# A change to a kernel

A Trainium2 kernel in Tile. Each change is traced through the code before it is run; then its result is given, and at the end why.

## The inputs

From the reference program:

~~~python
D_MODEL = 1024
BATCH = 1
SEQ = 2048
DEPTH = 2
GRID_W = 64
CTX_LEN = 256
N_EVEN = (DEPTH + 1) // 2
N_ODD = DEPTH // 2
NORM_EPS = 1e-6
SSD_WIDTH = D_MODEL
SSD_HEAD_DIM = 64
SSD_HEADS = SSD_WIDTH // SSD_HEAD_DIM
SSD_GROUPS = 4
SSD_STATE = 128
SSD_CONV = 5
SSD_CHUNK = 128
CONV_CH = SSD_WIDTH + 2 * SSD_GROUPS * SSD_STATE
S5_WIDTH = D_MODEL // 2
S5_GROUP = 16
S5_GROUPS = S5_WIDTH // S5_GROUP
S5_STATE = 64
DT_MIN = 1e-3
DT_MAX = 1e-1
EVEN_CUTS = [SSD_WIDTH, SSD_WIDTH + CONV_CH, SSD_WIDTH + CONV_CH + 2 * SSD_HEADS,
             SSD_WIDTH + CONV_CH + 2 * SSD_HEADS + S5_WIDTH]
EVEN_IN = EVEN_CUTS[-1] + S5_WIDTH
EVEN_OUT = SSD_WIDTH + S5_WIDTH
ATTN_HEAD_DIM = 64
ATTN_Q_HEADS = D_MODEL // ATTN_HEAD_DIM
ATTN_KV_HEADS = 4
ATTN_Q_BLOCK = 128
Q_W = ATTN_Q_HEADS * ATTN_HEAD_DIM
KV_W = ATTN_KV_HEADS * ATTN_HEAD_DIM
ODD_CUTS = [Q_W, Q_W + KV_W, Q_W + 2 * KV_W]
ODD_IN = 2 * Q_W + 2 * KV_W
ROPE_PAIRS = ATTN_HEAD_DIM // 4
ROPE_THETA = 10000.0
~~~

The reference program's inputs, by name, type and shape:

~~~text
x: float32 [1, 2048, 1024]
c: float32 [1, 1024]
ctx: float32 [1, 256, 1024]
c_ctx: float32 [1024]
ada_w: float32 [2, 1024, 3072]
ada_b: float32 [2, 3072]
ev_w_in: float32 [1, 1024, 4128]
ev_conv_w: float32 [1, 2048, 5]
ev_conv_b: float32 [1, 2048]
ev_dt_bias: float32 [1, 2, 16]
ev_a_log: float32 [1, 2, 16]
ev_d_ssd: float32 [1, 16]
ev_ssd_norm: float32 [1, 1024]
ev_lam_re: float32 [1, 2, 32, 64]
ev_lam_im: float32 [1, 2, 32, 64]
ev_log_step: float32 [1, 2, 32]
ev_b_re: float32 [1, 32, 64, 16]
ev_b_im: float32 [1, 32, 64, 16]
ev_c_re: float32 [1, 2, 32, 16, 64]
ev_c_im: float32 [1, 2, 32, 16, 64]
ev_d_s5: float32 [1, 512]
ev_glu_w: float32 [1, 512, 512]
ev_glu_b: float32 [1, 512]
ev_w_out: float32 [1, 1536, 1024]
od_w_in: float32 [1, 1024, 2560]
od_q_gain: float32 [1, 64]
od_k_gain: float32 [1, 64]
od_w_out: float32 [1, 1024, 1024]
final_gain: float32 [1024]
~~~

## The kernel

This version passes the check below. Parts that the changes do not touch are left out, as marked.

~~~python
import math
from contextlib import ExitStack
import concourse.bass as bass
import concourse.tile as tile
from concourse import mybir
from concourse._compat import with_exitstack
from concourse.masks import make_identity
F32 = mybir.dt.float32
F32R = mybir.dt.float32r
F16 = mybir.dt.float16
BF16 = mybir.dt.bfloat16
AF = mybir.ActivationFunctionType
# ... lines 13 to 16 left out
P = 128
DM = 1024
KC = DM // P
T = 2304
# ... lines 21 to 25 left out
        self.ctx, self.tc, self.nc, self.I, self.S = ctx, tc, tc.nc, I, S
def sub_lo(eng, lo, full, hi):
    eng.tensor_tensor(out=lo, in0=full, in1=hi.bitcast(F32), op=ALU.subtract)
def mm3(nc, ps, ah, al, bh, bl, n, first=True, last=True):
    for k in range(n):
        nc.tensor.matmul(ps, ah(k), bh(k), start=first and k == 0, stop=False)
        nc.tensor.matmul(ps, ah(k), bl(k), start=False, stop=False)
        nc.tensor.matmul(ps, al(k), bh(k), start=False, stop=last and k == n - 1)
def rms_rstd(E, pool, x, width, tag, junk):
    nc = E.nc
    ss = pool.tile([P, 1], F32, tag=tag + "s", name=tag + "s")
    nc.scalar.activation(out=junk, in_=x, func=AF.Square, accum_out=ss)
    r = pool.tile([P, 1], F32, tag=tag + "r", name=tag + "r")
    nc.gpsimd.tensor_scalar(out=r, in0=ss, scalar1=1.0 / width, scalar2=EPS, op0=ALU.mult, op1=ALU.add)
    nc.gpsimd.tensor_tensor(out=r, in0=r, in1=E.mhalf, op=ALU.pow)
    return r
# ... lines 42 to 46 left out
def modulation(E, parts, width, pool, wps, bufs=2, psbufs=1, ahead=None, bank=None):
    nc, I, S = E.nc, E.I, E.S
    jobs = [dict(layer=l, c=c, col=col) for l, c0, c1, col in parts for c in range(c0, c1, width)]
    n = width // P
    def fetch(j):
        J = jobs[j]
        J["w"] = pool.tile([P, KC, width], F32, tag="adaw", name="adaw", bufs=bufs)
        b, o = divmod(J["c"], 512)
        for ks in (slice(0, KC // 2), slice(KC // 2, KC)):
# ... lines 56 to 63 left out
    def rows(J):
        J["m"] = pool.tile([2, width], F32, tag="modr", name="modr")
        nc.scalar.activation(out=J["m"], in_=J["ps"][0:2, :width], func=AF.Copy)
        c = J["c"] - 2 * DM
        if c >= 0:
            nc.sync.dma_start(out=S["gate"][J["layer"], :, c:c + width], in_=J["m"])
    def turn(J):
        if J["c"] < 2 * DM:
            J["pt"] = wps.tile([P, 4, 2], F32, tag="modt", name="modt", bufs=1)
            for k in range(n):
                nc.tensor.transpose(J["pt"][:, k, :], J["m"][:, k * P:(k + 1) * P], E.ident[0:2, 0:2])
    def store(J):
        if J["c"] < 2 * DM:
            a, k0 = divmod(J["c"] // P, KC)
            nc.vector.tensor_scalar(out=J["col"][:, a, k0:k0 + n], in0=J["pt"][:, :n], scalar1=float(a), scalar2=None,
# ... lines 79 to 89 left out
def late_modulation(E, pool, wps, bank):
    return modulation(E, [(0, 2 * DM, 3 * DM, None), (1, 0, 3 * DM, E.col1)], 256, pool, wps, bank=bank)
def even_projections(E, last):
    nc, I, S, tc = E.nc, E.I, E.S, E.tc
    v, gp = nc.vector, nc.gpsimd
    NT = T // P
    with ExitStack() as ctx:
# ... lines 97 to 103 left out
        tps = ctx.enter_context(tc.tile_pool(name="ev_tp", bufs=3, space=PSUM, reuse_waits="tile"))
# ... lines 105 to 112 left out
        def split(blk):
            wh = wpool.tile([P, KC, P], F32R, tag="wh", name="wh", bufs=4)
            wl = wpool.tile([P, KC, P], F32R, tag="wl", name="wl", bufs=4)
            for h, r in enumerate(raw.pop(blk)):
                ks = slice(h * KC // 2, (h + 1) * KC // 2)
                nc.scalar.activation(out=wh[:, ks], in_=r, func=AF.Copy)
# ... lines 119 to 131 left out
        def to_natural(pool, src, dst, t0, n, c0):
# ... lines 133 to 136 left out
            o = pool.tile([P, 512], F32, tag="nat", name="nat")
# ... lines 138 to 141 left out
        with tc.tile_pool(name="ev_st", bufs=2, reuse_waits="tile") as st:
            X = {}
            def load(ti, queue=nc.sync):
                x = st.tile([P, DM], F32, tag="x", name="x", bufs=3)
# ... lines 146 to 148 left out
            def norm(ti):
                x = X[ti]
                r = rms_rstd(E, st, x, DM, "nx", st.tile([P, 512], F32, tag="nat", name="junk").bitcast(BF16))
                v.tensor_scalar(out=x, in0=x, scalar1=r, scalar2=None, op0=ALU.mult)
            def transposed(ti, q):
                i, t = where[ti]
                s = 1 if i == 0 else 0
                tk = slice(t * P, (t + 1) * P)
                x = X[ti]
                ks = slice(4 * q, 4 * q + 4)
                pt = tps.tile([P, 512], F32, tag="tp", name="tp")
                for k in range(4):
                    nc.tensor.transpose(pt[:, k * P:(k + 1) * P], x[:, (4 * q + k) * P:(4 * q + k + 1) * P], E.ident)
                a = st.tile([P, 4, P], F32, tag="a", name="a")
                for k in range(4):
                    kk = 4 * q + k
                    nc.scalar.activation(out=a[:, k], in_=pt[:, k * P:(k + 1) * P], func=AF.Identity,
# ... lines 166 to 178 left out
            def prepare(n):
                nonlocal ready
                for _ in range(n):
                    if ready < 2 * NT:
                        ti, q = divmod(ready, 2)
# ... lines 184 to 190 left out
            for i, (t0, n) in enumerate(TB):
                for blk in range(4):
# ... lines 193 to 200 left out
                    o = st.tile([P, 512], F32, tag="act", name="act")
                    nc.scalar.activation(out=o[:, :n], in_=ps[:, :n], func=AF.Copy)
                    nc.sync.dma_start(out=S["uT"][blk * P:(blk + 1) * P, t0:t0 + n], in_=o[:, :n])
                    later.append(lambda o=o, t0=t0, n=n, blk=blk: to_natural(st, o, S["un"], t0, n, blk * P))
# ... lines 205 to 211 left out
        def halo(r, n, prev):
            if prev is None:
# ... lines 214 to 234 left out
        def time_step_weights():
# ... lines 236 to 238 left out
            nc.scalar.activation(out=w[0], in_=dr, func=AF.Copy)
# ... lines 240 to 242 left out
        for cb in range(16):
            w = W.pop(cb + 4)
            prev = None
            for i, (t0, n) in enumerate(TB):
# ... lines 247 to 255 left out
                nc.scalar.activation(out=r[:, 2:2 + n], in_=ps[:, :n], func=AF.Copy)
# ... lines 257 to 263 left out
        for i in (2, 1, 0, 4, 3):
# ... lines 265 to 267 left out
            o = cpool.tile([P, 512], F32, tag="act", name="act", bufs=4) if i != 3 else last
# ... lines 269 to 271 left out
    return lambda: nc.sync.dma_start(out=S["dtT"][:, TB[3][0]:TB[3][0] + TB[3][1]], in_=last[0:32])
NCH = T // P
BORDER = [1, 0] + list(range(NCH - 1, 1, -1))
def ssd_prepare(E, sp, bank):
    nc, I, S = E.nc, E.I, E.S
# ... lines 277 to 336 left out
    v.tensor_tensor(out=fl(q), in0=fl(x), in1=fl(lnd), op=ALU.subtract)
# ... lines 338 to 340 left out
    for d in range(2):
# ... lines 342 to 345 left out
        pt = bank()[:, :W1]
        nc.tensor.matmul(pt, ones[:, 2], f1(la), start=True, stop=True)
        yield
        v.tensor_tensor(out=f1(q), in0=pt, in1=f1(x), op=ALU.subtract)
        nc.scalar.activation(out=f1(e), in_=pt, func=AF.Exp)
# ... lines 351 to 353 left out
    v.tensor_tensor(out=fl(lnd), in0=fl(lnd), in1=fl(x), op=ALU.subtract)
# ... lines 355 to 374 left out
    def tile(self, i, shape, dt, name):
        return self.pool.tile(shape, dt, tag=f"g{i}", name=name)
# ... lines 377 to 385 left out
def gate_weights(nc, slots, engines, dst, src, c0):
# ... lines 387 to 394 left out
    for k in range(0, n, 2):
        hi, lo = [w[k // 2] for w in dst]
        fetch(k + 2)
        raw = raws.pop(0)
        nc.scalar.activation(out=hi, in_=raw, func=AF.Copy)
        sub_lo(engines[k // 2 % len(engines)], lo, raw, hi)
# ... lines 401 to 403 left out
def ssd(E, keep, slots):
    nc, I, S, tc = E.nc, E.I, E.S, E.tc
    v, gp = nc.vector, nc.gpsimd
    NBK = 256
    hv = lambda t: t.rearrange("p (h q) -> p h q", q=64)
    with ExitStack() as outer:
# ... lines 410 to 423 left out
        def split_chunk(a, c):
            nc.scalar.activation(out=AH[:, c % 2], in_=a, func=AF.Copy)
# ... lines 426 to 437 left out
        def load_decays(h, pool):
            c, j = divmod(h, 2)
# ... lines 440 to 447 left out
        def mask(h, d):
            c, j = divmod(h, 2)
# ... lines 450 to 453 left out
        def decays(h, d, i0=0, i1=8):
            c, j = divmod(h, 2)
# ... lines 456 to 458 left out
        def both(h):
            c, j = divmod(h, 2)
# ... lines 461 to 467 left out
        def decay(d, c, sin):
            s = xq.tile([P, 1024], F32, tag="s", name="s")
            if sin is not None:
# ... lines 471 to 473 left out
        def state(psum, b, xw, s, first, j):
            ps = psum.tile([P, 512], F32, tag="st", name="st")
# ... lines 476 to 479 left out
            sl = slice(j * 512, (j + 1) * 512)
            if first:
# ... lines 482 to 484 left out
        with ExitStack() as ctx:
            wp = ctx.enter_context(tc.tile_pool(name="sg_w", bufs=1, reuse_waits="tile"))
            sp = ctx.enter_context(tc.tile_pool(name="sg_s", bufs=1, reuse_waits="tile"))
# ... lines 488 to 490 left out
            tps = ctx.enter_context(tc.tile_pool(name="sg_t", bufs=2, space=PSUM, reuse_waits="tile"))
            sps = ctx.enter_context(tc.tile_pool(name="sg_p", bufs=2, space=PSUM, reuse_waits="tile"))
# ... lines 493 to 499 left out
            def load_s5(n):
                tb = slice(n * NBK, (n + 1) * NBK)
# ... lines 502 to 512 left out
            NB_ = T // NBK
            ORDER = list(reversed(range(NB_)))
# ... lines 515 to 525 left out
            def gate_unit(n, o, gT):
                ps = mps.tile([P, 512], F32, tag="mm", name="mm")
                os_ = slice(o * P, (o + 1) * P)
# ... lines 529 to 533 left out
            def activate(n):
# ... lines 535 to 539 left out
                for q in range(2):
                    pt = tps.tile([P, 512], F32, tag="tp", name="tp")
                    for k in range(2):
                        for t in range(2):
                            nc.tensor.transpose(pt[:, (2 * k + t) * P:(2 * k + t + 1) * P],
                                                YT[n][t][:, (2 * q + k) * P:(2 * q + k + 1) * P], E.ident)
                    for k in range(2):
                        kk = 2 * q + k
                        v.scalar_tensor_tensor(out=uT[:, kk], in0=uT[:, kk], scalar=cols[:, kk:kk + 1],
                                               in1=pt[:, k * NBK:(k + 1) * NBK], op0=ALU.mult, op1=ALU.add)
                    ks = slice(2 * q, 2 * q + 2)
# ... lines 551 to 561 left out
                for x, t, r, ks in ge:
                    v.scalar_tensor_tensor(out=x, in0=t, scalar=1.0, in1=x, op0=ALU.add, op1=ALU.mult)
                    nc.scalar.activation(out=yh[:, ks], in_=uT[:, ks], func=AF.Copy)
                    sub_lo(v, yl[:, ks], uT[:, ks], yh[:, ks])
                    yield
            def glu_unit(n, o, gT, out_):
                yh, yl = GLU[n]
                ps = mps.tile([P, 512], F32, tag="mm", name="glu")
                os_ = slice(o * P, (o + 1) * P)
# ... lines 571 to 590 left out
            def sweep_step():
# ... lines 592 to 596 left out
                for j in range(2):
                    state(sps, b, xw, s, sb[0] is None, j)
# ... lines 599 to 631 left out
            for i, n in enumerate(ORDER):
                ahead = lambda j: ORDER[i + j] if i + j < NB_ else None
                gT = sp.tile([P, 4, NBK], F32, tag="gT", name="gT")
                act = activate(n)
                pre = ahead_steps() if i == NB_ - 1 else iter(())
                if i:
                    next(act)
                    if ahead(1) is not None:
                        load_s5(ahead(1))
                for o in range(4):
# ... lines 642 to 655 left out
                    if 2 < i < NB_ - 1 and o == 0:
# ... lines 657 to 660 left out
                if ahead(1) is not None:
                    split_block(ahead(1))
                if ahead(2) is not None:
# ... lines 664 to 677 left out
        with ExitStack() as ctx:
# ... lines 679 to 682 left out
            psum = ctx.enter_context(tc.tile_pool(name="so_p", bufs=2, space=PSUM, reuse_waits="tile"))
# ... lines 684 to 697 left out
            def norm(c):
                C[c]["r"] = rms_rstd(E, yz, C[c]["y"], DM, "yr", C[c]["z"])
# ... lines 700 to 708 left out
            def weights(h):
                c, j = divmod(h, 2)
# ... lines 711 to 734 left out
            def across(c, j, sf):
                D = C[c]
                for d, st in ((0, sf), (1, D["sb"])):
                    if st is None:
                        continue
                    po = psum.tile([P, 512], F32, tag="yo", name="yo")
                    for gg in range(2):
                        g = 2 * j + gg
                        nc.tensor.matmul(po[:, gg * 256:(gg + 1) * 256], D["cT"][:, g], st[:, g * 256:(g + 1) * 256],
# ... lines 744 to 768 left out
            for h in range(NH + 1):
                c, j = divmod(h, 2)
# ... lines 771 to 782 left out
                for u in {NH - 3: (h, h + 1), NH - 2: (h + 1,)}.get(h, (h,)):
                    if 2 < u < NH and h < NH - 1:
                        z_unit(*divmod(u, 2))
# ... lines 786 to 791 left out
                for t in TY.pop(h - 1, ()):
                    cc, jj = divmod(h - 1, 2)
# ... lines 794 to 808 left out
                if live:
                    pd = inner(c, j)
                    if c + 1 < NCH:
                        state(stp, C[c]["b"], C[c]["xw"], SF[c + 1], SF[c] is None, j)
# ... lines 813 to 828 left out
NK = T // 16
# ... lines 830 to 854 left out
def cmul(eng, outr, outi, ar, ai, br, bi, t0, t1):
# ... lines 856 to 860 left out
    tt(out=outr, in0=outr, in1=t0, op=ALU.subtract)
# ... lines 862 to 871 left out
def s5_parameters(E):
    nc, I, S, tc = E.nc, E.I, E.S, E.tc
    v = nc.vector
    with tc.tile_pool(name="s5p", bufs=1, reuse_waits="tile") as sp:
# ... lines 876 to 878 left out
        lr, li, st, ph, r, q = mk("lr"), mk("li"), mk("st"), mk("ph"), mk("r"), mk("q")
        nc.sync.dma_start(out=lr, in_=I["lam_re"])
        nc.sync.dma_start(out=li, in_=I["lam_im"])
        nc.sync.dma_start(out=st, in_=I["log_step"])
# ... lines 883 to 890 left out
        exp_accurate(nc, sp, st, st, [P, NG])
        v.tensor_tensor(out=ph, in0=li, in1=st, op=ALU.mult)
        v.tensor_tensor(out=st, in0=lr, in1=st, op=ALU.mult)
        exp_accurate(nc, sp, st, st, [P, NG])
# ... lines 895 to 902 left out
        sn, cs = mk("sn"), mk("cs")
        nc.scalar.activation(out=sn, in_=r, func=AF.Sin)
        nc.scalar.activation(out=cs, in_=r, func=AF.Sin, scale=0.5)
        v.tensor_tensor(out=cs, in0=cs, in1=cs, op=ALU.mult)
        v.tensor_scalar(out=cs, in0=cs, scalar1=-2.0, scalar2=1.0, op0=ALU.mult, op1=ALU.add)
        ar, ai = PWr[:, 1], PWi[:, 1]
        v.tensor_tensor(out=ar, in0=st, in1=cs, op=ALU.mult)
        v.tensor_tensor(out=ai, in0=st, in1=sn, op=ALU.mult)
# ... lines 911 to 922 left out
        v.tensor_tensor(out=f_i, in0=t0, in1=t1, op=ALU.subtract)
# ... lines 924 to 934 left out
        F, B = slice(0, 64), slice(64, P)
        for w, pb, pc in ((PWr, R["PBr"], R["PCr"]), (PWi, R["PBi"], R["PCi"])):
            v.tensor_copy(pb[F], w[F, 0:16][:, ::-1])
            v.tensor_copy(pb[B], w[B, 0:16])
            v.tensor_copy(pc[F], w[F, 0:17][:, ::-1])
# ... lines 940 to 947 left out
def s5(E, finish, slots):
    nc, I, S, tc = E.nc, E.I, E.S, E.tc
    NB = NG // 8
    F, B = slice(0, 64), slice(64, P)
    v, gp = nc.vector, nc.gpsimd
    with ExitStack() as ctx:
        pp = ctx.enter_context(tc.tile_pool(name="s5par", bufs=1, reuse_waits="tile"))
        RT = pp.tile([P, sum(w for _, w in S5R[2:])], F32, tag="RT", name="RT")
        R = s5_views(RT, S5R[2:])
        uT = pp.tile([P, NG, 2, NK], F32, tag="s5uT", name="s5uT")
        V = pp.tile([P, NK + 1, 2, NG], F32, tag="s5V", name="s5V")
        ctx.enter_context(tc.manual_schedule())
        def ctable(pr, pi, xr, xi, n, conj, o_r, o_i, tile_, engines):
# ... lines 961 to 969 left out
            er.tensor_tensor(out=o_r, in0=o_r, in1=t, op=ALU.add if conj else ALU.subtract)
# ... lines 971 to 973 left out
            ei.tensor_tensor(out=o_i, in0=o_i, in1=t2, op=ALU.subtract if conj else ALU.add)
        with tc.tile_pool(name="s5a", bufs=2, reuse_waits="tile") as sa, tc.tile_pool(name="s5b", bufs=3, space=PSUM, reuse_waits="tile") as bps:
            first = sum(w for _, w in S5R[:4])
            R0 = sa.tile([P, first], F32, tag="R0", name="R0", bufs=1)
            nc.sync.dma_start(out=R0, in_=S["s5r"][:, :first])
            R0 = s5_views(R0, S5R[:4])
            U, US, BM, UV = {}, {}, {}, {}
            def load_u(bt):
                if bt < NB:
                    c0 = P * bt
                    U[bt] = [sa.tile([n, 16, P], F32, tag="u" + c, name="u" + c) for c, n in (("l", P), ("c", KCTX))]
                    for t, rows in zip(U[bt], (slice(NCTX, None), slice(0, NCTX))):
                        nc.sync.dma_start(out=t, in_=S["un"][rows, c0:c0 + P].rearrange("(k s) c -> k s c", s=16))
            def by_group(bt):
                if bt < NB:
                    US[bt] = []
                    for c, t in zip("lc", U.pop(bt)):
                        w = sa.tile([t.shape[0], 8, 16, 16], F32, tag="us" + c, name="us" + c)
                        nc.scalar.activation(out=w, in_=t.rearrange("k s (g j) -> k g s j", j=16), func=AF.Copy)
                        US[bt].append(w.rearrange("k g s j -> k g (s j)"))
                        yield
            def tables_b(j, engines):
                if j < NG // 4:
                    sl = slice(4 * j, 4 * j + 4)
# ... lines 998 to 1000 left out
            def front_u(g):
                if g < NG:
                    us, gl = US[g // 8], g % 8
                    pu = bps.tile([P, 2, NK], F32, tag="pu", name="pu")
                    for sb in range(2):
                        bs = slice(sb * P, (sb + 1) * P)
                        nc.tensor.transpose(pu[:, sb, 0:KCTX], us[1][:, gl, bs], E.ident[:KCTX, :KCTX])
                        nc.tensor.transpose(pu[:, sb, KCTX:], us[0][:, gl, bs], E.ident)
                    v.tensor_copy(uT[:, g], pu)
            def front_b(g):
                if g < NG:
                    pb = bps.tile([P, 2, 2, P], F32, tag="pb", name="pb")
                    for ri, t in enumerate(BM[g // 4]):
                        for sb in range(2):
                            nc.tensor.transpose(pb[:, ri, sb], t[:, g % 4, sb * 8:sb * 8 + 8].rearrange("p s j -> p (s j)"), E.ident)
                    UV[g] = slots.tile(6 + g % 3, [P, 2, 2, P], F32, "bT")
                    nc.scalar.activation(out=UV[g], in_=pb, func=AF.Copy)
            def chunk_inputs(g):
                bT = UV.pop(g)
                pv = bps.tile([P, 2, NK], F32, tag="pv", name="pv", bufs=2)
                for ri in range(2):
                    for sb in range(2):
                        nc.tensor.matmul(pv[:, ri], bT[:, ri, sb], uT[:, g, sb], start=(sb == 0), stop=(sb == 1))
                vo = lambda a, lo, hi: V[a, lo:hi, :, g].rearrange("p k r -> p r k")
                nc.scalar.activation(out=vo(F, 1, NK + 1), in_=pv[F], func=AF.Copy)
                v.tensor_copy(vo(B, 1, KCTX + 1)[:, :, ::-1], pv[B, :, 0:KCTX])
                v.tensor_copy(vo(B, KCTX + 1, NK + 1)[:, :, ::-1], pv[B, :, KCTX:])
# ... lines 1028 to 1062 left out
        def load_tt(g, tt=None):
            if tt is None:
# ... lines 1065 to 1073 left out
        def own_chunk(g):
            py = ps.tile([P, 2, NK], F32, tag="pu", name="py")
# ... lines 1076 to 1078 left out
            nc.scalar.activation(out=uT[:, g], in_=py, func=AF.Copy)
        AHEAD = dict(zip(range(OWN0, NK - 1, 7), [*range(0, 20, 2), 17, *range(20, 28, 2)]))
        EARLY = set(AHEAD.values())
        with tc.tile_pool(name="s5s", bufs=2, reuse_waits="tile") as ss:
# ... lines 1083 to 1085 left out
            def inputs(q):
                for n, t in zip(("bbr", "bbi"), L48):
                    for a, o in ((F, 0), (B, 16), (slice(0, P), 32)):
                        nc.scalar.activation(out=t[a, :, o:o + 16], in_=R[n][a, 4 * q:4 * q + 4], func=AF.Copy)
            def tables(q):
                sl = slice(4 * q, 4 * q + 4)
# ... lines 1092 to 1094 left out
            def tables_mm(q):
                for g in (0, 2):
                    Q = ss.tile([48, 2, 272], F32, tag="Q", name="Q", bufs=2)
                    for gl in range(2):
                        pq = ps.tile([48, 272], F32, tag="pv", name="pq")
                        for ri in range(2):
                            nc.tensor.matmul(pq, L48[ri][:, g + gl], fl(CT[q][ri][:, g + gl], 0, 17), start=(ri == 0), stop=(ri == 1))
                        nc.scalar.activation(out=Q[:, gl], in_=pq, func=AF.Copy)
# ... lines 1103 to 1109 left out
            mods = late_modulation(E, ss, mps, lambda: ps.tile([P, 512], F32, tag="pb", name="modps"))
# ... lines 1111 to 1133 left out
        steps = ssd_prepare(E, ctx.enter_context(tc.tile_pool(name="ssd_p", bufs=1, reuse_waits="tile")),
                            lambda: ps.tile([P, 288], F32, tag="pv", name="prep"))
        def states(q):
            H = sy.tile([P, 2, 4, NK], F32, tag="H", name="H")
            hin = lambda a, lo, hi, ri: V[a, lo:hi, ri, 4 * q:4 * q + 4].rearrange("p k g -> p g k")
            HQ[q] = H
            for ri in range(2):
                nc.scalar.activation(out=H[F, ri], in_=hin(F, 0, NK, ri), func=AF.Copy)
# ... lines 1142 to 1144 left out
        def outputs(g):
            q, gl = divmod(g, 4)
            H = HQ[q]
            py = ps.tile([P, 2, NK], F32, tag="pu", name="py")
# ... lines 1149 to 1157 left out
            else:
                nc.scalar.activation(out=yT, in_=py, func=AF.Copy)
            return yT
        def back(g, yT):
            q, gl = divmod(g, 4)
# ... lines 1163 to 1165 left out
            po = ps.tile([P, 2, 2, P], F32, tag="pb", name="po")
# ... lines 1167 to 1169 left out
            cs = slice(gl * 16, gl * 16 + 16)
            v.tensor_copy(yl[:, :, cs][:, ::-1], po[:, 0].rearrange("p a (t i) -> p (a t) i", i=16))
            nc.scalar.activation(out=yc[:, :, cs][:, ::-1], in_=po[0:KCTX, 1].rearrange("p a (t i) -> p (a t) i", i=16), func=AF.Copy)
# ... lines 1173 to 1178 left out
        def gate_parts():
            hi, lo = E.w1
# ... lines 1181 to 1185 left out
            def split(k):
                for i, w in enumerate(E.w1):
                    w.append(slots.part(2 + 2 * k + i))
                nc.scalar.activation(out=hi[k], in_=raws[k], func=AF.Copy)
                sub_lo(gp, lo[k], raws[k], hi[k])
# ... lines 1191 to 1202 left out
        E.w1, E.a = ([], []), []
# ... lines 1204 to 1211 left out
        for g in range(NG):
# ... lines 1213 to 1228 left out
            if prev:
                back(*prev)
            prev = cur
        back(*prev)
        for _ in steps:
            pass
NQH, NKV, HD = 16, 4, 64
def split_raw(nc, eng, hi, lo, raw):
    nc.scalar.activation(out=hi, in_=raw, func=AF.Copy)
    sub_lo(eng, lo, raw, hi)
def even_output_odd_projections(E, finish, keep):
    nc, I, S, tc = E.nc, E.I, E.S, E.tc
    v, gp = nc.vector, nc.gpsimd
    NT = T // P
    with ExitStack() as ctx:
        tp = ctx.enter_context(tc.tile_pool(name="od_r", bufs=2, reuse_waits="tile"))
        sp = ctx.enter_context(tc.tile_pool(name="od_s", bufs=2, reuse_waits="tile"))
        mps = ctx.enter_context(tc.tile_pool(name="od_p", bufs=5, space=PSUM, reuse_waits="tile"))
        tps = ctx.enter_context(tc.tile_pool(name="od_t", bufs=3, space=PSUM, reuse_waits="tile"))
# ... lines 1248 to 1251 left out
        def load_e(i):
            Y[i] = sp.tile([P, DM], F32, tag="h", name="y")
# ... lines 1254 to 1259 left out
        def load_x(i):
            X[i] = xp.tile([P, DM], F32, tag="x", name="x")
            c0 = i * P - NCTX
            nc.sync.dma_start(out=X[i], in_=I["ctx"][i * P:(i + 1) * P, :] if c0 < 0 else I["x"][c0:c0 + P, :])
        def split_s5(i):
            ch, cl, o = AB[i][2:]
            nc.scalar.activation(out=ch, in_=o, func=AF.Copy)
            sub_lo(gp, cl, o, ch)
        def transpose_y(i, q):
# ... lines 1269 to 1271 left out
            pt = tps.tile([P, 512], F32, tag="tp", name="tp")
            for k in range(4):
                kk = 4 * q + k
                nc.tensor.transpose(pt[:, k * P:(k + 1) * P], Y[i][:, kk * P:(kk + 1) * P], E.ident)
            ks = slice(4 * q, 4 * q + 4)
            p4 = pt.rearrange("p (k t) -> p k t", t=P)
            nc.scalar.activation(out=AB[i][0][:, ks], in_=p4, func=AF.Copy)
# ... lines 1279 to 1298 left out
        def fetch_w(b, k, tag):
            if tag is None:
# ... lines 1301 to 1317 left out
        def split_e(j):
# ... lines 1319 to 1324 left out
            for i in range(2):
                g = cols[:, k + i:k + i + 1]
                nc.scalar.activation(out=eh[:, i], in_=raw[:, i], func=AF.Copy, scale=g)
                v.scalar_tensor_tensor(out=el[:, i], in0=raw[:, i], scalar=g, in1=eh[:, i].bitcast(F32),
                                       op0=ALU.mult, op1=ALU.subtract)
        def gains():
            for i, n in enumerate(("q_gain", "k_gain")):
# ... lines 1332 to 1334 left out
                sw = lambda a: a.rearrange("p (x y c) -> p x y c", x=2, y=2)
                gp.tensor_scalar(out=sw(gn[:, i, 1]), in0=sw(gn[:, i, 0])[:, :, ::-1], scalar1=1.0, scalar2=None, op0=ALU.mult)
# ... lines 1337 to 1342 left out
        def residual(i, c, po):
            cs = slice(c * 512, (c + 1) * 512)
            g = gate[1 if i * P < NCTX else 0]
            t = tp.tile([P, 512], F32, tag="t1", name="t", bufs=3)
            v.tensor_tensor(out=t, in0=po, in1=g[:, cs], op=ALU.mult)
            gp.tensor_tensor(out=X[i][:, cs], in0=X[i][:, cs], in1=t, op=ALU.add)
# ... lines 1349 to 1359 left out
        def rotate(ps, nh, tab, ss):
# ... lines 1361 to 1363 left out
            if tab is None:
# ... lines 1365 to 1374 left out
        def store_split(t1, nb, dh, dl, r0, c0, eng=nc.sync):
            pt = tps.tile([P, 512], F32, tag="tp", name="tp")
            for b in range(nb):
                nc.tensor.transpose(pt[:, b * P:(b + 1) * P], t1[:, b * P:(b + 1) * P], E.ident)
            w = nb * P
            hi = tp.tile([P, 512], F32R, tag="qh", name="qh", bufs=1)
            lo = tp.tile([P, 512], F32R, tag="ql", name="ql", bufs=1)
            nc.scalar.activation(out=hi[:, :w], in_=pt[:, :w], func=AF.Copy)
            sub_lo(v, lo[:, :w], pt[:, :w], hi[:, :w])
            def store():
                for d, t in ((dh, hi), (dl, lo)):
                    eng.dma_start(out=d[r0:r0 + w, c0:c0 + P].rearrange("(b p) t -> p b t", p=P),
                                  in_=t[:, :w].bitcast(F32).rearrange("p (b t) -> p b t", t=P))
            if eng is nc.sync:
# ... lines 1389 to 1392 left out
        def load(ti):
            x = sp.tile([P, DM], F32, tag="h", name="h")
            nc.sync.dma_start(out=x, in_=S["h"][ti * P:(ti + 1) * P, :])
            cs = None
            if ti * P >= NCTX:
                cs = tp.tile([P, 2, HD], F32, tag="cs", name="cs", bufs=1)
                nc.sync.dma_start(out=cs, in_=I["rope"][ti * P - NCTX:(ti + 1) * P - NCTX])
            XS[ti] = (x, cs)
        def prepare_norm(ti):
            x, cs = XS[ti]
# ... lines 1403 to 1406 left out
            r = rms_rstd(E, tp, x.rearrange("p (k c) -> p k c", c=P), DM, "hr", al)
            v.tensor_scalar(out=x, in0=x, scalar1=r, scalar2=None, op0=ALU.mult)
            AS[ti] = (ah, al)
            if cs is not None:
                tabs = tp.tile([P, 2, 2, HD], F32, tag="tabs", name="tabs")
                for i in range(2):
                    gp.tensor_tensor(out=tabs[:, i], in0=cs, in1=gn[:, i], op=ALU.mult)
                TABS[ti] = tabs
        def prepare_transpose(ti, q):
# ... lines 1416 to 1418 left out
            pt = tps.tile([P, 512], F32, tag="tp", name="tp")
            for k in range(4):
                kk = 4 * q + k
                nc.tensor.transpose(pt[:, k * P:(k + 1) * P], x[:, kk * P:(kk + 1) * P], E.ident)
            a = sp.tile([P, 4, P], F32, tag="t2", name="a")
            for k in range(4):
                kk = 4 * q + k
                v.tensor_scalar(out=a[:, k], in0=pt[:, k * P:(k + 1) * P], scalar1=E.col1[:, 1, kk, s:s + 1],
                                scalar2=E.col1[:, 0, kk, s:s + 1], op0=ALU.mult, op1=ALU.add)
            ks = slice(4 * q, 4 * q + 4)
            nc.scalar.activation(out=ah[:, ks], in_=a, func=AF.Copy)
# ... lines 1430 to 1463 left out
        for s_ in (1, 0):
            gate[s_] = ep.tile([P, DM], F32, tag=f"gate{s_}", name=f"gate{s_}")
            nc.sync.dma_start(out=gate[s_], in_=S["gate"][0, s_:s_ + 1].broadcast_to([P, DM]))
# ... lines 1467 to 1532 left out
        for ti in range(NT):
# ... lines 1534 to 1551 left out
            nc.scalar.activation(out=o, in_=ps[:, 256:512], func=AF.Copy)
# ... lines 1553 to 1573 left out
            for b in range(2):
                ps = proj(b)
                run_later(LATE)
                ss = head_norm(ps, 8)
                t1 = rotate(ps, 8, TABS[ti][:, 0], ss)
                later.append(lambda t1=t1, b=b, c0=c0, queue=queue: store_split(
                    t1, 4, S["qh"], S["ql"], b * 512, c0, queue))
                if b == 0 and ti + 1 < NT:
                    prepare_transpose(ti + 1, 0)
                if ti == FIRST:
                    for k in range(0, 4, 2):
                        split_w(4, 4 * b + k, v)
                if ti + 1 == NT:
                    next(scale, None)
            for b in range(2):
                ps = proj(3 + b)
                run_later(0 if b else LATE)
                o = tp.tile([P, 512], F32, tag="t1", name="so", bufs=3)
                nc.scalar.activation(out=o, in_=ps, func=AF.Silu)
                queue.dma_start(out=S["sg"][c0:c0 + P, b * 512:(b + 1) * 512], in_=o)
                if b == 0 and ti + 1 < NT:
                    prepare_transpose(ti + 1, 1)
# ... lines 1596 to 1604 stand in the diff
VPOOL = (0, 2)
LOGP = 12 * math.log(2.0)
NS = T // P
SBANKS = [(0, 512), (512, 512), (1024, 512), (1536, 512), (2048, 256)]
def value_scale(E, pool, spool, psum, vm):
    nc = E.nc
    v = nc.vector
    m = pool.tile([P, 2], F32, tag="vm2", name="m")
    v.tensor_reduce(out=m[:, 0:1], in_=vm[:, 0], axis=AX.X, op=ALU.max)
    v.tensor_reduce(out=m[:, 1:2], in_=vm[:, 1], axis=AX.X, op=ALU.min)
    v.scalar_tensor_tensor(out=m[:, 0:1], in0=m[:, 1:2], scalar=-1.0, in1=m[:, 0:1], op0=ALU.mult, op1=ALU.max)
    one = spool.tile([1, P], F32, tag="vo", name="one", bufs=1)
    nc.gpsimd.memset(one, 1.0)
    yield
    pt = psum.tile([P, 512], F32, tag="tp", name="vt")
    nc.tensor.transpose(pt[0:1, 0:P], m[:, 0:1], E.ident)
    mm = pool.tile([1, 4], F32, tag="vmm", name="mm")
    v.tensor_reduce(out=mm[:, 0:1], in_=pt[0:1, 0:P], axis=AX.X, op=ALU.max)
    v.tensor_scalar(out=mm[:, 0:1], in0=mm[:, 0:1], scalar1=1e-30, scalar2=1e30, op0=ALU.max, op1=ALU.min)
    i32 = mybir.dt.int32
    v.tensor_scalar(out=mm[:, 1:2].bitcast(i32), in0=mm[:, 0:1].bitcast(i32), scalar1=23, scalar2=23,
                    op0=ALU.logical_shift_right, op1=ALU.logical_shift_left)
# ... lines 1627 to 1630 left out
    pb = psum.tile([P, 512], F32, tag="tp", name="vb")
    nc.tensor.matmul(pb[:, 0:2], one, mm[:, 2:4], start=True, stop=True)
    v.tensor_copy(E.vscale, pb[:, 0:2])
def odd_attention(E, out):
    nc, I, S, tc = E.nc, E.I, E.S, E.tc
    v, gp = nc.vector, nc.gpsimd
    with ExitStack() as ctx:
        kp = ctx.enter_context(tc.tile_pool(name="at_k", bufs=2, side="right", reuse_waits="tile"))
        sp = ctx.enter_context(tc.tile_pool(name="at_l", bufs=2, reuse_waits="tile"))
        vp = ctx.enter_context(tc.tile_pool(name="at_v", bufs=1, reuse_waits="tile"))
        pp = ctx.enter_context(tc.tile_pool(name="at_x", bufs=2, reuse_waits="tile"))
        wp = ctx.enter_context(tc.tile_pool(name="at_w", bufs=1, reuse_waits="tile"))
        sps = ctx.enter_context(tc.tile_pool(name="at_s", bufs=1, space=PSUM, reuse_waits="tile"))
        tps = ctx.enter_context(tc.tile_pool(name="at_t", bufs=3, space=PSUM, reuse_waits="tile"))
        ctx.enter_context(tc.manual_schedule())
        QB, QR, SG = {}, {}, {}
        def load_q(j):
            qt, kv = divmod(j, 4)
            qc = slice(qt * P, (qt + 1) * P)
            Q = []
            for n in ("qh", "ql"):
                t = kp.tile([P, 4, P], F32R, tag=n, name=n)
                src = S[n][kv * 256:(kv + 1) * 256, qc].rearrange("(h d) t -> d h t", d=HD)
# ... lines 1654 to 1658 left out
        KS = [(kp if kv < 2 else sp).tile([P, T], F32R, tag=f"KS{kv}", name=f"KS{kv}", bufs=1) for kv in range(NKV)]
        zero = kp.tile([P, 1], F32, tag="zero", name="zero", bufs=1)
        gp.memset(zero, 0.0)
        V2 = vp.tile([P, NS, NKV, 130], F16, tag="V2", name="V2")
        gp.memset(V2[:, :, :, 64:65], 1.0)
        W = {}
        fg = sp.tile([P, DM], F32, tag="fg", name="fg", bufs=1)
        gate = sp.tile([P, DM], F32, tag="h", name="gate", bufs=1)
        def load_keys(kv):
            for i, n in enumerate(("kh", "kl")):
                nc.sync.dma_start(out=KS[kv][64 * i:64 * i + 64].bitcast(F32), in_=S[n][kv * HD:(kv + 1) * HD, :])
        RAWV = vp.tile([P, 4 * KC, 256], F32, tag="wl", name="vraw")
        def load_values():
            for c in range(0, NS, 3):
                nc.sync.dma_start(out=RAWV[:, c:c + 3], in_=S["v"][c * P:(c + 3) * P].rearrange("(c p) e -> p c e", p=P))
        def values(i):
            cs = slice(3 * i, 3 * i + 3)
            x = RAWV[:, cs].rearrange("p c (k d) -> p (c k) d", d=HD)
            vv = V2[:, cs].rearrange("p c k e -> p (c k) e")
            nc.scalar.activation(out=vv[:, :, 0:64], in_=x, func=AF.Copy, scale=E.vscale[:, 0:1])
            if i in VPOOL:
                gp.tensor_scalar(out=x, in0=x, scalar1=E.vscale[:, 0:1], scalar2=0.0, op0=ALU.mult, op1=ALU.add)
                gp.tensor_tensor(out=vv[:, :, 65:129], in0=x, in1=vv[:, :, 0:64], op=ALU.subtract)
            else:
                v.scalar_tensor_tensor(out=vv[:, :, 65:129], in0=x, scalar=E.vscale[:, 0:1], in1=vv[:, :, 0:64],
                                       op0=ALU.mult, op1=ALU.subtract)
        OW = {}
        def out_weights(u, b):
            n = u - 1
            k, half = divmod(n, 2)
            if b == 1 and half == 1 and 0 <= k + 1 < KC:
                OW[k + 1] = sp.tile([P, DM], F32, tag=("oh", "ol")[k % 2], name="wr", bufs=1)
                nc.sync.dma_start(out=OW[k + 1], in_=I["od_wo"][:, k + 1])
            if b == 1 and n == 0:
                for w in ("wh", "wl"):
                    W[w] = (wp if w == "wh" else vp).tile([P, KC, DM], F32R, tag=w, name=w)
            if b == 3 and 0 < n <= 2 * KC:
                kk, h = divmod(n - 1, 2)
                cs = slice(h * 512, h * 512 + 512)
                split_raw(nc, v, W["wh"][:, kk, cs], W["wl"][:, kk, cs], OW[kk][:, cs])
            if b == 3 and 0 <= n < 2 * KC:
                cs = slice(half * 512, half * 512 + 512)
                gp.tensor_tensor(out=OW[k][:, cs], in0=OW[k][:, cs], in1=gate[:, cs], op=ALU.mult)
        QT = [None] * 16
        UN = {}
        NB_ = len(SBANKS)
        todo, small = [], []
        def unit(u):
            return u // 16, (u // 4) % 4, u % 4
        def s_step(u, b):
            qt, kv, hh = unit(u)
            if b == 0:
                if hh == 0 and u // 4 + 1 < 64:
                    load_q(u // 4 + 1)
                UN[u] = dict(mx=kp.tile([P, 8], F32, tag="mx", name="mx", bufs=4),
                             st=pp.tile([P, T], F32, tag="st", name="st", bufs=3))
            st, mx = UN[u]["st"], UN[u]["mx"]
            Q = QB[u // 4]
            c0, n = SBANKS[b]
            ps = sps.tile([P, 512], F32, tag="s", name="s", bufs=3)
            for i in range(2):
                nc.tensor.matmul(ps[:, :n], Q[i][:, hh], KS[kv][:, c0:c0 + n], start=(i == 0), stop=(i == 1))
            v.tensor_tensor_reduce(out=st[:, c0:c0 + n], in0=ps[:, :n], in1=zero.to_broadcast([P, n]), scale=1.0,
                                   scalar=NEG if b == 0 else mx[:, b - 1:b], op0=ALU.add, op1=ALU.max,
                                   accum_out=mx[:, b:b + 1])
            if b == NB_ - 1:
                v.tensor_scalar(out=mx[:, 6:7], in0=mx[:, 4:5], scalar1=-1.0, scalar2=LOGP, op0=ALU.mult, op1=ALU.add)
        def exp_step(u, b):
            if b not in EXPS:
                return
# ... lines 1729 to 1734 stand in the diff
            pt = tps.tile([P, 512], F32, tag="tp", name="tp")
            for k in range(n // P):
                if k == n // P - 1:
                    between()
# ... lines 1739 to 1776 stand in the diff
                QR[kv % 2] = sp.tile([P, 4, 130], F32, tag="r", name="r")
            R = QR[kv % 2]
            nc.scalar.activation(out=R[:, hh, 0:129], in_=pv[:, 0:129], func=AF.Copy)
            if hh == 3:
                oc = QT[qt][:, kv * 256:(kv + 1) * 256].rearrange("p (h d) -> p h d", d=HD)
                rs = sp.tile([P, 4, 1], F32, tag="rs", name="rs")
                v.reciprocal(rs, R[:, :, 64:65])
                v.tensor_scalar(out=rs, in0=rs, scalar1=E.vscale[:, 1:2], scalar2=None, op0=ALU.mult)
                of = QT[qt][:, kv * 256:(kv + 1) * 256]
                sgk = SG[qt][:, kv * 256:(kv + 1) * 256]
                small.extend([
                    lambda: gp.tensor_tensor(out=oc, in0=R[:, :, 0:64], in1=R[:, :, 65:129], op=ALU.add),
                    lambda: gp.tensor_tensor(out=oc, in0=oc, in1=rs.to_broadcast([P, 4, HD]), op=ALU.mult),
                    lambda: gp.tensor_tensor(out=of, in0=of, in1=sgk, op=ALU.mult)])
            del UN[u]
            if u % 16 == 15:
                todo.extend(finish(qt))
        def finish(qt):
            qc = slice(qt * P, (qt + 1) * P)
            o = QT[qt]
            F = {}
            def tr(q):
                if q == 0:
                    F["h"] = sp.tile([P, DM], F32, tag="h", name="h", bufs=1)
                    nc.sync.dma_start(out=F["h"], in_=S["h"][NCTX + qt * P:NCTX + (qt + 1) * P, :])
                    F["oh"] = sp.tile([P, KC, P], F32R, tag="oh", name="oh", bufs=1)
                    F["ol"] = sp.tile([P, KC, P], F32R, tag="ol", name="ol", bufs=1)
                pt = tps.tile([P, 512], F32, tag="tp", name="tp")
                for k in range(4):
                    kk = 4 * q + k
                    nc.tensor.transpose(pt[:, k * P:(k + 1) * P], o[:, kk * P:(kk + 1) * P], E.ident)
                ks = slice(4 * q, 4 * q + 4)
                p4 = pt.rearrange("p (k t) -> p k t", t=P)
                nc.scalar.activation(out=F["oh"][:, ks], in_=p4, func=AF.Copy)
                sub_lo(v, F["ol"][:, ks], p4, F["oh"][:, ks])
            def mm(c, k):
                cs = slice(c * 512, (c + 1) * 512)
                if k == 0:
                    F["po"] = sps.tile([P, 512], F32, tag="s", name="po", bufs=3)
                po, oh, ol = F["po"], F["oh"], F["ol"]
                wh, wl = W["wh"][:, k, cs], W["wl"][:, k, cs]
                nc.tensor.matmul(po, oh[:, k], wh, start=(k == 0), stop=False)
                nc.tensor.matmul(po, oh[:, k], wl, start=False, stop=False)
                nc.tensor.matmul(po, ol[:, k], wh, start=False, stop=(k == KC - 1))
# ... lines 1821 to 1833 stand in the diff
        last = NU * NB_
        load_keys(0)
        load_values()
        for kv in range(1, NKV):
# ... lines 1838 to 1862 stand in the diff
                todo.pop(0)()
        while small:
            small.pop(0)()
        while todo:
            todo.pop(0)()
SCRATCH = {
    "aT": (KC, P, T), "uT": (512, T), "un": (T, 512), "xn": (T, 1024), "bn": (T, 512),
    "bT": (512, T), "cT": (512, T), "dtT": (32, T),
    "gate": (2, 2, DM), "acs": (2, NCH, 16, P), "y": (T, 1024), "sb": (NCH, P, 1024), "s5o": (512, T),
    "ssdr": (P, 4, 2 * NCH * 16), "E": (NG, 16, ESZ), "s5r": (P, sum(w for _, w in S5R)), "y5": (T, 512), "h": (T, 1024),
    "qh": (1024, 2048), "ql": (1024, 2048), "kh": (256, T), "kl": (256, T), "v": (T, 256), "sg": (2048, 1024),
}
@with_exitstack
def tile_hybrid(ctx, tc, I, out, phases=None, preload=None, dumps=None):
    nc = tc.nc
    on = lambda p: phases is None or p in phases
    dpool = ctx.enter_context(tc.tile_pool(name="scratch", bufs=1, space=DRAM, reuse_waits="tile"))
    S = {k: dpool.tile(list(s), F32, tag=k, name=k) for k, s in SCRATCH.items()}
    for k, ap in (preload or {}).items():
        nc.sync.dma_start(out=S[k], in_=ap)
    E = Env(ctx, tc, I, S)
    const = ctx.enter_context(tc.tile_pool(name="const", bufs=1, reuse_waits="tile"))
    E.const = const
    E.ident = const.tile([P, P], F32, tag="ident", name="ident")
    make_identity(nc, E.ident)
    E.mhalf = const.tile([P, 1], F32, tag="mhalf", name="mhalf")
    nc.gpsimd.memset(E.mhalf, -0.5)
    E.vscale = const.tile([P, 2], F32, tag="vscale", name="vscale")
    E.sc = const.tile([P, KC, 2], F32, tag="sc", name="sc")
    E.col0 = const.tile([P, 2, KC, 2], F32, tag="col0", name="col0")
    E.col1 = const.tile([P, 2, KC, 2], F32, tag="col1", name="col1")
    nc.sync.dma_start(out=E.sc, in_=I["cc"])
    nc.scalar.activation(out=E.sc, in_=E.sc, func=AF.Silu)
    with ExitStack() as start:
# ... lines 1897 to 1902 left out
        if on("M"):
            steps = modulation(E, [(0, 0, 2 * DM, E.col0)], 512, mp, mps, 4, 2, 2)
# ... lines 1905 to 1910 left out
    with tc.tile_pool(name="dts", bufs=1, side="right", reuse_waits="tile") as dts:
# ... lines 1912 to 1914 left out
        slots = Slots(early.enter_context(tc.tile_pool(name="slots", bufs=1, reuse_waits="tile")))
# ... lines 1916 to 1919 left out
    if on("N") and not on("S"):
        with tc.tile_pool(name="mod_s", bufs=2, reuse_waits="tile") as mp, tc.tile_pool(name="mod_p", bufs=2, space=PSUM, reuse_waits="tile") as mps:
            for f in late_modulation(E, mp, mps):
                f()
    if on("B") and not on("S"):
        with tc.tile_pool(name="pr_s", bufs=1, reuse_waits="tile") as mp, tc.tile_pool(name="pr_p", bufs=2, space=PSUM, reuse_waits="tile") as mps:
            for _ in ssd_prepare(E, mp, lambda: mps.tile([P, 288], F32, tag="pv", name="prep")):
                pass
    with ExitStack() as keep:
        last = ssd(E, keep, slots) if on("B") else [lambda: None] * 3
        early.close()
        if on("C"):
            even_output_odd_projections(E, last, keep)
        else:
            for f in last:
                f()
    if on("F"):
# ... lines 1937 to 1949 left out
def _prep(inputs):
# ... lines 1951 to 1975 left out
    L["ev_cols"] = np.concatenate([f["ev_d_s5"][0].reshape(4, P), f["ev_glu_b"][0].reshape(4, P),
                                   f["ev_ssd_norm"][0].reshape(8, P)]).T
# ... lines 1978 to 1993 left out
    arrays, I = {}, {}
    for name, a in _prep(inputs).items():
        arrays[f"in_{name}_dram"] = a
        I[name] = nc.dram_tensor(f"in_{name}_dram", a.shape, mybir.dt.from_np(a.dtype), kind="ExternalInput").ap()
# ... lines 1998 to 2002 left out
~~~

## The check

Each version is built for the chip and then run in the instruction-level simulator with its race detector on. The run must end, and the outputs must be finite and agree with the reference within bounds. A version can fail by a data race, a semaphore race, a deadlock, NaN or inf, wrong values, a read of memory that it has not written, or a refusal by the build. The simulator fills memory that was never written with NaN and refuses most reads of bytes that still belong to an earlier tile. Tile gives a tile its slot at its first write; tiles of one tag take their slots in the order in which the code first writes them, while other ready work may be reordered; a deadlock over slots is found when the kernel is built.

## Change 1, to the kernel above

~~~diff
--- before.py
+++ after.py
@@ -1596,9 +1596,9 @@
         run_later()
         nc.scalar.activation(out=tp.tile([P, 8], F32, tag="ss", name="e", bufs=3)[:, 0:1], in_=E.mhalf[:, 0:1], func=AF.Exp)
 NEG = -3.4e38
-POOL_BANKS = (0, 2)
-EXPS = {1: (0, 1024), 4: (1024, 1280)}
-PVD, HB = 4, 8
+EXPS = {0: (0, 1024), 2: (1024, 1280)}
+DW, DB, NSTEP = 1024, 2, 1
+HB = 4
 SMALLB = (1, 3)
 VSTEP = 5
 LATE = 1
@@ -1729,6 +1729,19 @@
             st, mx = UN[u]["st"], UN[u]["mx"]
             c0, n = EXPS[b]
             nc.scalar.activation(out=st[:, c0:c0 + n], in_=st[:, c0:c0 + n], func=AF.Exp, bias=mx[:, 6:7])
+        def n_step(u, b):
+            if b == NSTEP:
+                UN[u]["nat"] = pp.tile([P, 2, DW], F16, tag="nat", name="nat", bufs=2)
+            nat = UN[u]["nat"]
+            k = b - NSTEP
+            if k < DW // 512:
+                cs = slice(k * 512, (k + 1) * 512)
+                p = UN[u]["st"][:, cs]
+                gp.tensor_scalar(out=nat[:, 0, cs], in0=p, scalar1=1.0, scalar2=0.0, op0=ALU.mult, op1=ALU.add)
+                gp.tensor_tensor(out=nat[:, 1, cs], in0=p, in1=nat[:, 0, cs], op=ALU.subtract)
+            else:
+                UN[u]["T"] = pp.tile([P, 2 * DW // P, P], F16, tag="T", name="T", bufs=2)
+                nc.sync.dma_start_transpose(out=UN[u]["T"], in_=nat.rearrange("p a c -> p (a c)"))
         def t_step(u, b, between):
             st = UN[u]["st"]
             c0, n = SBANKS[b]
@@ -1739,38 +1752,35 @@
                 nc.tensor.transpose(pt[:, k * P:(k + 1) * P], st[:, c0 + k * P:c0 + (k + 1) * P], E.ident)
             hi = pp.tile([P, 512], F16, tag="hi", name="hi", bufs=HB)
             lo = pp.tile([P, 512], F16, tag="lo", name="lo", bufs=HB)
-            if b in POOL_BANKS:
-                p = pp.tile([P, 512], F32, tag="p", name="p")
-                nc.scalar.activation(out=p[:, :n], in_=pt[:, :n], func=AF.Copy)
-                gp.tensor_scalar(out=hi[:, :n], in0=p[:, :n], scalar1=1.0, scalar2=0.0, op0=ALU.mult, op1=ALU.add)
-                gp.tensor_tensor(out=lo[:, :n], in0=p[:, :n], in1=hi[:, :n], op=ALU.subtract)
-            else:
-                nc.scalar.activation(out=hi[:, :n], in_=pt[:, :n], func=AF.Copy)
-                v.tensor_tensor(out=lo[:, :n], in0=pt[:, :n], in1=hi[:, :n], op=ALU.subtract)
+            nc.scalar.activation(out=hi[:, :n], in_=pt[:, :n], func=AF.Copy)
+            v.tensor_tensor(out=lo[:, :n], in0=pt[:, :n], in1=hi[:, :n], op=ALU.subtract)
             UN[u][b] = (hi, lo)
         def pv_step(u, b):
             qt, kv, hh = unit(u)
-            if b == 0:
+            if b == DB:
                 UN[u]["pv"] = sps.tile([P, 130], F32, tag="pv", name="pv", bufs=2)
             pv = UN[u]["pv"]
-            hi, lo = UN[u][b]
             c0, n = SBANKS[b]
             for k in range(n // P):
                 c = c0 // P + k
-                cs = slice(k * P, (k + 1) * P)
-                sw = c > 0 and k == n // P - 1
-                for w in (1, 0) if sw else (0, 1):
+                if b < DB:
+                    hi, lo = [UN[u]["T"][:, i * (DW // P) + c, :] for i in range(2)]
+                else:
+                    hi, lo = [t[:, k * P:(k + 1) * P] for t in UN[u][b]]
+                first = b == DB and k == 0
+                end = b == DB - 1 and k == n // P - 1
+                for w in (0, 1) if first else (1, 0) if k == n // P - 1 else (0, 1):
                     if w == 0:
-                        nc.tensor.matmul(pv[:, 0:129], hi[:, cs], V2[:, c, kv, 0:129], start=(c == 0), stop=(c == NS - 1))
+                        nc.tensor.matmul(pv[:, 0:129], hi, V2[:, c, kv, 0:129], start=first, stop=end)
                     else:
-                        nc.tensor.matmul(pv[:, 0:65], lo[:, cs], V2[:, c, kv, 0:65], start=False, stop=False)
+                        nc.tensor.matmul(pv[:, 0:65], lo, V2[:, c, kv, 0:65], start=False, stop=False)
         def pv_end(u, b):
             qt, kv, hh = unit(u)
-            if b < NB_ - 1:
+            if b != DB - 1:
                 return
             pv = UN[u]["pv"]
             if u % 16 == 0:
-                QT[qt] = sp.tile([P, DM], F32, tag="o", name="o")
+                QT[qt] = sp.tile([P, DM], F32, tag="o", name="o", bufs=1)
                 SG[qt] = sp.tile([P, DM], F32, tag="sg", name="sg", bufs=1)
                 nc.sync.dma_start(out=SG[qt], in_=S["sg"][qt * P:(qt + 1) * P, :])
             if hh == 0:
@@ -1821,13 +1831,13 @@
                 if k == KC - 1:
                     v.tensor_tensor(out=F["h"][:, cs], in0=po, in1=F["h"][:, cs], op=ALU.add)
             def norm():
-                F["r"] = rms_rstd(E, sp, F["h"], DM, "fr", o)
+                F["r"] = rms_rstd(E, sp, F["h"].rearrange("p (k c) -> p k c", c=P), DM, "fr", F["oh"])
             def end(c):
                 h, cs = F["h"], slice(c * 512, (c + 1) * 512)
                 v.scalar_tensor_tensor(out=h[:, cs], in0=h[:, cs], scalar=F["r"], in1=fg[:, cs], op0=ALU.mult, op1=ALU.mult)
                 if c:
                     nc.sync.dma_start(out=out[qc, :], in_=h)
-            return ([lambda: None] * 4 + [lambda q=q: tr(q) for q in range(2)]
+            return ([lambda: None] * 2 + [lambda q=q: tr(q) for q in range(2)]
                     + [lambda c=c, k=k: mm(c, k) for c in range(2) for k in range(KC)]
                     + [norm, lambda: end(0), lambda: end(1)])
         NU = 256
@@ -1838,25 +1848,30 @@
             load_keys(kv)
         nc.sync.dma_start(out=gate, in_=S["gate"][1, 0:1].broadcast_to([P, DM]))
         nc.sync.dma_start(out=fg, in_=I["final_gain"].broadcast_to([P, DM]))
-        for i in range(-2 * NB_, last + PVD + 2):
+        TSTEP = {0: 2, 1: 3, 2: 4}
+        PVSTEP = {0: (1, 0), 1: (1, 1), 2: (0, 2), 3: (0, 3), 4: (0, 4)}
+        for i in range(-2 * NB_, last + 3):
             u, b = divmod(i, NB_)
             if 0 <= i + VSTEP < NS // 3:
                 values(i + VSTEP)
             out_weights(u, b)
             if i + 2 * NB_ < last:
                 s_step(u + 2, b)
-            pvs = [divmod(j, NB_) for j in ((i - PVD - 1, i - PVD) if i % 2 else ()) if 0 <= j < last]
+            back, pb = PVSTEP[b]
+            pu = u - back if 0 <= u - back < NU else None
             def products():
-                for j in pvs:
-                    pv_step(*j)
-            if 0 <= i < last:
-                t_step(u, b, products)
+                if pu is not None:
+                    pv_step(pu, pb)
+            if 0 <= u < NU and b in TSTEP:
+                t_step(u, TSTEP[b], products)
             else:
                 products()
-            for j in pvs:
-                pv_end(*j)
-            if 0 <= i + NB_ < last:
+            if pu is not None:
+                pv_end(pu, pb)
+            if 0 <= u + 1 < NU:
                 exp_step(u + 1, b)
+                if NSTEP <= b <= NSTEP + DW // 512:
+                    n_step(u + 1, b)
             if small and b in SMALLB:
                 small.pop(0)()
             if todo and i % 3 == 0:
~~~

### Trace

1. Diff in order.
   - Constants: `POOL_BANKS`, `PVD` and `HB=8` go. `EXPS` becomes `{0: (0, 1024), 2: (1024, 1280)}`, with `DW=1024, DB=2, NSTEP=1, HB=4`.
   - `n_step` is new: tags `nat` and `T` in `pp`, Pool arithmetic, and a transposing DMA on sync.
   - `t_step` loses tag `p` and its Pool branch.
   - `pv_step` starts at bank 2, ends at bank 1, and reads `T` for banks 0 and 1.
   - `pv_end` fires on bank 1; tag `o` goes to `bufs=1`.
   - `norm` writes its junk to `F["oh"]`; the `finish` list leads with two empty entries, not four.
   - The main loop uses `TSTEP` and `PVSTEP` and ends at `last + 3`.

2. Exponentials. `(1024, 1280)` ends at 2304 = T, so both pieces cover `st`. In loop unit u, `exp_step(u + 1, 0)` needs `mx[:, 6:7]` of u+1, which `s_step` wrote at b=4 one unit before. `t_step(u, 2)` at b=0 reads columns 1024 to 1535, which were exponentiated at b=2 of unit u-1. Ordered by data.

3. `n_step`. For unit u+1, b=1 fills columns 0..511, b=2 fills 512..1023, and b=3 allocates `T` and issues the DMA. Both halves follow the exponential of b=0. First trip: u=-1, unit 0. Last: u=254, unit 255. Operands are SBUF only, so Pool can reach them. Are all of `nat`'s bytes written before the DMA? Two 512-column writes for each of index 0 and 1 give 2x1024; yes.

4. Transpose DMA. F16 is 2-byte, 128 partitions is a multiple of 16, the destination is SBUF, and the issuer is sync, all matching the Trainium skill's DMA transpose constraints. All these transposes come from one issuer, so the two-stream corruption does not arise. Whether the 3-D output form puts 128-column block j at `T[:, j, :]` the Trainium skill does not say; `i * (DW // P) + c` assumes it.

5. Products. For unit u: bank 2 at step 5u+2, 3 at 5u+3, 4 at 5u+4, 0 at 5u+5, 1 at 5u+6. `UN[u][2..4]` are made at 5u, 5u+1, 5u+2, and `T` at 5(u-1)+3. The first matmul has w=0 with `start=first`; every last k swaps to (1, 0), so the final matmul is the w=0 one with `stop=end`. One bit clear per group, and each `pv` has its own bank. Unit 255 ends at i=1281 of a loop that reaches 1282. Closed by `range(-2 * NB_, last + 3)`.

6. Slots of `st` (3). `s_step(u + 2, 0)` at step 5u takes the slot of unit u-1, whose last read is `t_step(u-1, 4)` at step 5u-3. Earlier in code, so it is free to drain.

7. Space per partition. Added: `nat` 2x4096 and `T` 2x4096 = 16384. Removed: `p` 2x2048 = 4096, `hi` and `lo` 8x1024 = 8192, one `o` 4096, total 16384. Net zero.

8. Tag `o` at one buffer. `pv_end(15)` runs at i=81 and extends `todo`. The next `o` is first written by a `small` entry from `pv_end(19)` at i=101. `tr(1)`, the last reader now that `norm` uses `F["oh"]`, runs well before that (step 10). Also, the third `small` entry at i=86 precedes `tr(1)`. No problem.

9. Tag `sg`, one buffer. `pv_end(16)` at i=86 issues the new SG DMA before the `small` pop of the same step, which is the old SG's last read. Formerly the pop was at 88 and the load at 89. Is that a cycle? The DMA waits on sync for a Pool operation, and the Pool work up to that operation needs only DMAs issued earlier (`nat` of unit 16 was drained by the DMA at i=78). No cycle between engines is visible, though a strictly global order would stop here too.

10. Timing of `finish(0)`. `todo` is extended at i=81, and 81 % 3 == 0, so the first empty entry pops in that same step, the second at 84, `tr(0)` at 87, `tr(1)` at 90. Formerly `pv_end` of unit 15 ran at i=83, four empties popped at 84, 87, 90, 93, and `tr(0)` ran at 96.

11. What does `tr(0)` claim? `F["h"]` (tag `h`) follows `gate`, whose last read is `out_weights` with n=15, u=16, b=3, i=83. That is before 87. `F["oh"]` and `F["ol"]` have tags `oh` and `ol`, `bufs=1`, in `sp`, shared with `OW[k + 1] = sp.tile([P, DM], F32, tag=("oh", "ol")[k % 2], name="wr", bufs=1)`.

12. Which OW tile holds `oh` last? `OW[7]` is made with k=6, so its tag is `oh`. Its last reader: `if b == 3 and 0 < n <= 2 * KC`, `kk, h = divmod(n - 1, 2)`. kk=7 comes from n=15 and n=16; n=16 means u=17, b=3, i=88. So `split_raw(nc, v, ...)` reads `OW[7][:, 512:1024]` at i=88 through `nc.scalar.activation`, then VectorE. `OW[6]` has tag `ol` and is last read with n=14, i=78; that tag is clear.

13. At i=87, `tr(0)` runs `nc.scalar.activation(out=F["oh"][:, ks], ...)`, the first write of the next `oh` tile. It needs `OW[7]` released, and that release needs the ScalarE read issued at i=88, behind it on the same queue. ScalarE is strict FIFO by the Trainium skill's engine queue depths. So the write waits on an instruction behind it. Could reordering lift the read? The block runs under `tc.manual_schedule()`, which fixes code order for each engine as far as the printed lines show; then the cycle is closed. It occurs once, for qt=0, and is certain rather than a matter of timing. In the old code `tr(0)` at 96 came after 88.

14. Remaining: `norm` junk in `F["oh"]` has shape [P, KC, P] to match the rearranged `h`, and it follows all `mm` entries in `todo`. Harmless.

15. Weighing: the certain fault is step 13, a slot cycle on tag `oh` at i=87 against i=88, which the build should meet before any simulation. The `sg` inversion of step 9 points the same way under a stricter order. The transpose layout in step 4 is a lesser risk. The forecast is a deadlock.

Verdict before the run: it deadlocks (chance of passing: 8 in 100).

### Result

The version deadlocked.

~~~text
DeadlockException: Deadlock detected!
Tile oh_23020 (needed by I-23027, InstActivation from kernel.py::1820) is waiting for a slot of tag 'oh' (without tag= or offset=, a tile's tag is its name) of pool 'at_l' (bufs=1); all of that tag's slots are held by wr_22664.
Tile s_23091 (needed by I-23092, InstMatmult from kernel.py::1720) is waiting for a slot of tag 's' (without tag= or offset=, a tile's tag is its name) of pool 'at_s' (bufs=3); all of that tag's slots are held by s_23031, s_23045, s_23062.
If the tiles on a line above must be live at the same time, raise bufs= for their tag or give some of them another tag.
  line 2014, in kernel: with _tile.TileContext(nc) as tc:
~~~

## Trying a fix

Steps 11 to 13 found this fault. oh_23020 is the tile of `tr(0)` at i=87, and wr_22664 is `OW[7]`, held for the ScalarE read at i=88. The waiting s_23091, behind s_23031, s_23045 and s_23062, is likely a consequence.

~~~diff
--- before.py
+++ after.py
@@ -1838,5 +1838,5 @@
                 if c:
                     nc.sync.dma_start(out=out[qc, :], in_=h)
-            return ([lambda: None] * 2 + [lambda q=q: tr(q) for q in range(2)]
+            return ([lambda: None] * 3 + [lambda q=q: tr(q) for q in range(2)]
                     + [lambda c=c, k=k: mm(c, k) for c in range(2) for k in range(KC)]
                     + [norm, lambda: end(0), lambda: end(1)])
~~~

Three empty entries pop at 81, 84 and 87, so `tr(0)` runs at 90, after the split at 88. `tr(1)` comes at s+12 to s+14, before tag `o` is rewritten at s+20, with s the step of `pv_end`. The 24 entries finish by s+71, inside the 80-step period. No space is added. The message names no `sg` tile, so that order seems harmless. The layout of the transposing DMA remains the main untested risk. Chance of passing: 84 in 100.

The patched version passed the check.

The run confirms that popping `tr(0)` at step 90 clears the deadlock and that no fault stood behind it, in the check and not on a chip. It cures the fault: the slot's last read now comes before its next write. Given up is three steps of the earlier start of `finish`. Giving `OW[7]` another tag should also break this cycle, if another 4096 bytes per partition fit; that was not run. For unit 255 the forecast's "finish by s+71" does not hold: the closing `while todo` drains it.

## Why change 1 failed

The rule comes from the code and the stated check: a tile takes its slot at its first write, and that write waits until the tile that holds the slot has had its last use, whatever that tile is called. The wait is a deadlock when that last use in turn stands behind the write, on the same engine queue or through other waits. Here the write and the ScalarE read of `OW[7]` at i=88, which the release also needs, both stand on the ScalarE queue, and the VectorE read follows that ScalarE read. Before the change, an end at i=83 and four empty entries put `tr(0)` at 96, past the last `split_raw`.

On a chip. The build stops while the instructions are being ordered, so no program exists and nothing reaches a chip.

The trace in hindsight. Steps 12 and 13 decided it, and their counts hold. The passing run settles step 9: the patched version keeps the `SG` load at `u % 16 == 0` ahead of the third `small` entry at i=86, so that inversion is no cycle. It also lets the block layout doubted in step 4 pass in the simulator. Step 13 rested partly on how `tc.manual_schedule()` keeps code order, which no printed line shows; the result agrees with it.

To carry over. When a change makes a deferred step run earlier in a manually ordered loop, recount the step at which it first writes each tag against the last use of the tile whose slot it takes, whatever that tile is named. If the write now comes first in the code, follow the queues and waits to see whether that last use stands behind the write.
